# Router weight and bias loads moved from the Activation queue to the SP queue, within the expert-weight prefetch loop

A Trainium2 kernel in raw Bass, reviewed for correctness before it was run.

## The reference

~~~python
import math
import jax, jax.numpy as jnp
from jax import lax
import numpy as np
D_MODEL = 2048
BATCH = 1
SEQ = 256
DEPTH = 1
DEC_BATCH = 8
DEC_SEQ = 4
PAST_LEN = 1024
PAGE_SIZE = 128
MIX_WIDTH = D_MODEL
A_WIDTH = MIX_WIDTH // 2
A_GROUPS = 8
A_CH = A_WIDTH // A_GROUPS
A_CHUNK = 128
B_WIDTH = MIX_WIDTH - A_WIDTH
B_HEADS = 8
B_HEAD_DIM = B_WIDTH // B_HEADS
B_KV_HEADS = 2
B_GQA = B_HEADS // B_KV_HEADS
IDX_HEADS = 16
IDX_DIM = 64
TOPK_MAX = 256
Q_BLOCK = 128
REL_BUCKETS = 32
REL_MAX_DIST = 128
MEM_LEN = 256
MEM_HEADS = 4
MEM_HEAD_DIM = 128
MEM_WIDTH = MEM_HEADS * MEM_HEAD_DIM
N_GROUPS = 4
EXPERTS_PER_GROUP = 4
N_EXPERTS = N_GROUPS * EXPERTS_PER_GROUP
TOP_K_IN_GROUP = 2
EXPERT_FF = 512
EPS = 1e-6
IN_SIZES = (A_WIDTH, A_WIDTH, B_HEADS * B_HEAD_DIM, B_KV_HEADS * B_HEAD_DIM, B_KV_HEADS * B_HEAD_DIM, IDX_HEADS * IDX_DIM, IDX_DIM, IDX_HEADS)
IN_COLS = 2 * A_WIDTH + B_HEADS * B_HEAD_DIM + 2 * B_KV_HEADS * B_HEAD_DIM + IDX_HEADS * IDX_DIM + IDX_DIM + IDX_HEADS
kernel_name = 'hymba_gmlp_dsa_hmoe_decode_step'
def rms_norm(x, gain):
    xf = x.astype(jnp.float32)
    y = xf * lax.rsqrt(jnp.mean(xf * xf, axis=-1, keepdims=True) + EPS)
    return (y * gain.astype(jnp.float32)).astype(x.dtype)
def t5_bucket(dist):
    max_exact = REL_BUCKETS // 2
    d = jnp.maximum(dist, 0)
    ratio = jnp.log(jnp.maximum(d, 1).astype(jnp.float32) / max_exact) / math.log(REL_MAX_DIST / max_exact)
    large = jnp.minimum(max_exact + (ratio * (REL_BUCKETS - max_exact)).astype(jnp.int32), REL_BUCKETS - 1)
    return jnp.where(d < max_exact, d, large)
def gather_rows(rows, idx):
    return jax.vmap(lambda r, i: r[i])(rows, idx)
def project_mixer(n, w_in, a_vnorm, b_qnorm, b_knorm):
    B, T, _ = n.shape
    p = jnp.einsum('btd,dc->btc', n, w_in)
    offs = [int(o) for o in np.cumsum(IN_SIZES)[:-1]]
    a_u, a_v, b_q, b_k, b_v, i_q, i_k, i_w = jnp.split(p, offs, axis=-1)
    u = jax.nn.gelu(a_u, approximate=False)
    vn = rms_norm(jax.nn.gelu(a_v, approximate=False).reshape(B, T, A_GROUPS, A_CH), a_vnorm)
    q = rms_norm(b_q.reshape(B, T, B_HEADS, B_HEAD_DIM), b_qnorm)
    k = rms_norm(b_k.reshape(B, T, B_KV_HEADS, B_HEAD_DIM), b_knorm)
    v = b_v.reshape(B, T, B_KV_HEADS, B_HEAD_DIM)
    qi = i_q.reshape(B, T, IDX_HEADS, IDX_DIM)
    wi = i_w * (IDX_HEADS ** -0.5)
    return u, vn, q, k, v, qi, wi, i_k
def spatial_mix(vc, a_ws, a_b):
    P = vc.shape[2]
    ws = a_ws[:, :P, :P] * jnp.tril(jnp.ones((P, P), a_ws.dtype))
    return jnp.einsum('gts,bnsgc->bntgc', ws, vc) + a_b[:, :P].T[None, None, :, :, None]
def indexer_scores(qi, wi, ki):
    s = jnp.einsum('bqhd,bld->bqhl', qi, ki).astype(jnp.float32) * (IDX_DIM ** -0.5)
    return jnp.einsum('bqh,bqhl->bql', wi.astype(jnp.float32), jax.nn.relu(s))
def sparse_attend(q, k_sel, v_sel, rel_b, valid):
    B, Q, H, Dh = q.shape
    K = k_sel.shape[2]
    qg = q.reshape(B, Q, B_KV_HEADS, B_GQA, Dh)
    logits = jnp.einsum('bqkgd,bqskd->bqkgs', qg, k_sel).astype(jnp.float32) * (Dh ** -0.5)
    logits = logits + rel_b.astype(jnp.float32).reshape(B, Q, K, B_KV_HEADS, B_GQA).transpose(0, 1, 3, 4, 2)
    logits = jnp.where(valid[:, :, None, None, :], logits, -jnp.inf)
    p = jax.nn.softmax(logits, axis=-1).astype(v_sel.dtype)
    o = jnp.einsum('bqkgs,bqskd->bqkgd', p, v_sel)
    return o.reshape(B, Q, H * Dh)
def dsa_prompt(q, k, v, qi, wi, ki, rel_bias):
    B, T = q.shape[:2]
    topk = min(TOPK_MAX, T // 4)
    key_pos = jnp.arange(T)
    def block(i):
        s = i * Q_BLOCK
        qb = lax.dynamic_slice_in_dim(q, s, Q_BLOCK, axis=1)
        qib = lax.dynamic_slice_in_dim(qi, s, Q_BLOCK, axis=1)
        wib = lax.dynamic_slice_in_dim(wi, s, Q_BLOCK, axis=1)
        qpos = s + jnp.arange(Q_BLOCK)
        sc = indexer_scores(qib, wib, ki)
        sc = jnp.where(key_pos[None, None, :] <= qpos[None, :, None], sc, -jnp.inf)
        _, sel = lax.top_k(sc, topk)
        valid = sel <= qpos[None, :, None]
        rel_b = rel_bias[t5_bucket(qpos[None, :, None] - sel)]
        return sparse_attend(qb, gather_rows(k, sel), gather_rows(v, sel), rel_b, valid)
    out = lax.map(block, jnp.arange(T // Q_BLOCK))
    return out.transpose(1, 0, 2, 3).reshape(B, T, B_WIDTH)
def dsa_sample(q, k_new, v_new, qi, wi, ki_new, cache_k, cache_v, cache_idx_k, page_table, rel_bias):
    Bd, S = q.shape[:2]
    past = page_table.shape[1] * PAGE_SIZE
    n_keys = past + S
    topk = min(TOPK_MAX, n_keys // 4)
    ki_past = cache_idx_k[page_table].reshape(Bd, past, IDX_DIM)
    ki_all = jnp.concatenate([ki_past, ki_new.astype(ki_past.dtype)], axis=1)
    qpos = past + jnp.arange(S)
    sc = indexer_scores(qi, wi, ki_all)
    sc = jnp.where(jnp.arange(n_keys)[None, None, :] <= qpos[None, :, None], sc, -jnp.inf)
    _, sel = lax.top_k(sc, topk)
    valid = sel <= qpos[None, :, None]
    sp = jnp.minimum(sel, past - 1)
    phys = gather_rows(page_table, sp // PAGE_SIZE)
    off = sp % PAGE_SIZE
    sn = jnp.clip(sel - past, 0, S - 1)
    is_past = (sel < past)[..., None, None]
    k_sel = jnp.where(is_past, cache_k[phys, off], gather_rows(k_new, sn).astype(cache_k.dtype))
    v_sel = jnp.where(is_past, cache_v[phys, off], gather_rows(v_new, sn).astype(cache_v.dtype))
    rel_b = rel_bias[t5_bucket(qpos[None, :, None] - sel)]
    return sparse_attend(q, k_sel, v_sel, rel_b, valid)
def memory_kv(mem, mem_wk, mem_wv, mem_knorm):
    B, M, _ = mem.shape
    mk = rms_norm(jnp.einsum('bmd,dc->bmc', mem, mem_wk).reshape(B, M, MEM_HEADS, MEM_HEAD_DIM), mem_knorm)
    mv = jnp.einsum('bmd,dc->bmc', mem, mem_wv).reshape(B, M, MEM_HEADS, MEM_HEAD_DIM)
    return mk, mv
def memory_attend(n, mk, mv, mem_wq, mem_qnorm, mem_wo):
    B, T, _ = n.shape
    q = rms_norm(jnp.einsum('btd,dc->btc', n, mem_wq).reshape(B, T, MEM_HEADS, MEM_HEAD_DIM), mem_qnorm)
    logits = jnp.einsum('bthd,bmhd->bhtm', q, mk.astype(q.dtype)).astype(jnp.float32) * (MEM_HEAD_DIM ** -0.5)
    p = jax.nn.softmax(logits, axis=-1).astype(n.dtype)
    o = jnp.einsum('bhtm,bmhd->bthd', p, mv.astype(n.dtype)).reshape(B, T, MEM_WIDTH)
    return jnp.einsum('btc,cd->btd', o, mem_wo)
def hier_moe(n, w_group, b_group, w_router, b_router, w_gate, w_up, w_down):
    B, T, D = n.shape
    xf = n.reshape(B * T, D)
    g_prob = jax.nn.softmax((xf @ w_group + b_group).astype(jnp.float32), axis=-1)
    g_sel = jnp.argmax(g_prob, axis=-1)
    g_gate = jnp.take_along_axis(g_prob, g_sel[:, None], axis=1)
    e_logits = (xf @ w_router + b_router).astype(jnp.float32).reshape(-1, N_GROUPS, EXPERTS_PER_GROUP)
    e_logits = jnp.take_along_axis(e_logits, g_sel[:, None, None], axis=1)[:, 0]
    top_w, top_i = lax.top_k(jax.nn.softmax(e_logits, axis=-1), TOP_K_IN_GROUP)
    top_w = top_w / jnp.sum(top_w, axis=-1, keepdims=True) * g_gate
    expert_id = g_sel[:, None] * EXPERTS_PER_GROUP + top_i
    combine = jnp.einsum('nk,nke->ne', top_w, jax.nn.one_hot(expert_id, N_EXPERTS, dtype=jnp.float32)).astype(xf.dtype)
    y = jnp.zeros_like(xf)
    for e in range(N_EXPERTS):
        h = jax.nn.silu(xf @ w_gate[e]) * (xf @ w_up[e])
        y = y + combine[:, e:e + 1] * (h @ w_down[e])
    return y.reshape(B, T, D)
def post_mixer(h, mix, mk, mv, w_out, norm_mem, mem_wq, mem_qnorm, mem_wo, norm_ffn,
               w_group, b_group, w_router, b_router, w_gate, w_up, w_down):
    h = h + jnp.einsum('btc,cd->btd', mix, w_out)
    h = h + memory_attend(rms_norm(h, norm_mem), mk, mv, mem_wq, mem_qnorm, mem_wo)
    return h + hier_moe(rms_norm(h, norm_ffn), w_group, b_group, w_router, b_router, w_gate, w_up, w_down)
def setup_inputs(seed: int = 0) -> dict:
    key = jax.random.key(seed)
    ks = jax.random.split(key, 40)
    def nrm(i, shape, scale):
        return jax.random.normal(ks[i], shape, jnp.float32) * scale
    def gain(i, shape):
        return 1.0 + nrm(i, shape, 0.02)
    L = DEPTH
    n_pages = PAST_LEN // PAGE_SIZE
    n_pool = (DEC_BATCH * n_pages * 5 + 3) // 4
    perm = jax.random.permutation(ks[0], n_pool)
    page_table = perm[:DEC_BATCH * n_pages].reshape(DEC_BATCH, n_pages).astype(jnp.int32)
    return {
        'x_prompt': nrm(1, (BATCH, SEQ, D_MODEL), 1.0),
        'x_sample': nrm(2, (DEC_BATCH, DEC_SEQ, D_MODEL), 1.0),
        'cache_k': nrm(3, (L, n_pool, PAGE_SIZE, B_KV_HEADS, B_HEAD_DIM), 1.0),
        'cache_v': nrm(4, (L, n_pool, PAGE_SIZE, B_KV_HEADS, B_HEAD_DIM), 1.0),
        'cache_idx_k': nrm(5, (L, n_pool, PAGE_SIZE, IDX_DIM), 1.0),
        'cache_mem_k': nrm(6, (L, DEC_BATCH, MEM_LEN, MEM_HEADS, MEM_HEAD_DIM), 1.0),
        'cache_mem_v': nrm(7, (L, DEC_BATCH, MEM_LEN, MEM_HEADS, MEM_HEAD_DIM), 1.0),
        'page_table': page_table,
        'mem_prompt': nrm(8, (BATCH, MEM_LEN, D_MODEL), 1.0),
        'norm_mix': gain(9, (L, D_MODEL)),
        'w_in': nrm(10, (L, D_MODEL, IN_COLS), D_MODEL ** -0.5),
        'a_vnorm': gain(11, (L, A_GROUPS, A_CH)),
        'a_ws': nrm(12, (L, A_GROUPS, A_CHUNK, A_CHUNK), A_CHUNK ** -0.5),
        'a_b': gain(13, (L, A_GROUPS, A_CHUNK)),
        'b_qnorm': gain(14, (L, B_HEAD_DIM)),
        'b_knorm': gain(15, (L, B_HEAD_DIM)),
        'rel_bias': nrm(16, (REL_BUCKETS, B_HEADS), 0.5),
        'w_out': nrm(17, (L, MIX_WIDTH, D_MODEL), MIX_WIDTH ** -0.5),
        'norm_mem': gain(18, (L, D_MODEL)),
        'mem_wq': nrm(19, (L, D_MODEL, MEM_WIDTH), D_MODEL ** -0.5),
        'mem_wk': nrm(20, (L, D_MODEL, MEM_WIDTH), D_MODEL ** -0.5),
        'mem_wv': nrm(21, (L, D_MODEL, MEM_WIDTH), D_MODEL ** -0.5),
        'mem_qnorm': gain(22, (L, MEM_HEAD_DIM)),
        'mem_knorm': gain(23, (L, MEM_HEAD_DIM)),
        'mem_wo': nrm(24, (L, MEM_WIDTH, D_MODEL), MEM_WIDTH ** -0.5),
        'norm_ffn': gain(25, (L, D_MODEL)),
        'w_group': nrm(26, (L, D_MODEL, N_GROUPS), D_MODEL ** -0.5),
        'b_group': nrm(27, (L, N_GROUPS), 0.01),
        'w_router': nrm(28, (L, D_MODEL, N_EXPERTS), D_MODEL ** -0.5),
        'b_router': nrm(29, (L, N_EXPERTS), 0.01),
        'w_gate': nrm(30, (L, N_EXPERTS, D_MODEL, EXPERT_FF), D_MODEL ** -0.5),
        'w_up': nrm(31, (L, N_EXPERTS, D_MODEL, EXPERT_FF), D_MODEL ** -0.5),
        'w_down': nrm(32, (L, N_EXPERTS, EXPERT_FF, D_MODEL), EXPERT_FF ** -0.5),
    }
def reference(x_prompt, x_sample, cache_k, cache_v, cache_idx_k, cache_mem_k, cache_mem_v, page_table,
              mem_prompt, norm_mix, w_in, a_vnorm, a_ws, a_b, b_qnorm, b_knorm, rel_bias, w_out,
              norm_mem, mem_wq, mem_wk, mem_wv, mem_qnorm, mem_knorm, mem_wo, norm_ffn,
              w_group, b_group, w_router, b_router, w_gate, w_up, w_down):
    hp, hs = x_prompt, x_sample
    Bp, T, _ = x_prompt.shape
    Bd, S, _ = x_sample.shape
    k_p, v_p, ki_p, mk_p, mv_p, k_s, v_s, ki_s, cv_s = [], [], [], [], [], [], [], [], []
    for l in range(DEPTH):
        ffn_args = (w_out[l], norm_mem[l], mem_wq[l], mem_qnorm[l], mem_wo[l], norm_ffn[l],
                    w_group[l], b_group[l], w_router[l], b_router[l], w_gate[l], w_up[l], w_down[l])
        u, vn, q, k, v, qi, wi, ki = project_mixer(rms_norm(hp, norm_mix[l]), w_in[l], a_vnorm[l], b_qnorm[l], b_knorm[l])
        a_out = u * spatial_mix(vn.reshape(Bp, T // A_CHUNK, A_CHUNK, A_GROUPS, A_CH), a_ws[l], a_b[l]).reshape(Bp, T, A_WIDTH)
        b_out = dsa_prompt(q, k, v, qi, wi, ki, rel_bias)
        mk, mv = memory_kv(mem_prompt, mem_wk[l], mem_wv[l], mem_knorm[l])
        hp = post_mixer(hp, jnp.concatenate([a_out, b_out], axis=-1), mk, mv, *ffn_args)
        k_p.append(k); v_p.append(v); ki_p.append(ki); mk_p.append(mk); mv_p.append(mv)
        u, vn, q, k, v, qi, wi, ki = project_mixer(rms_norm(hs, norm_mix[l]), w_in[l], a_vnorm[l], b_qnorm[l], b_knorm[l])
        a_out = u * spatial_mix(vn[:, None], a_ws[l], a_b[l]).reshape(Bd, S, A_WIDTH)
        b_out = dsa_sample(q, k, v, qi, wi, ki, cache_k[l], cache_v[l], cache_idx_k[l], page_table, rel_bias)
        hs = post_mixer(hs, jnp.concatenate([a_out, b_out], axis=-1), cache_mem_k[l], cache_mem_v[l], *ffn_args)
        k_s.append(k); v_s.append(v); ki_s.append(ki); cv_s.append(vn)
    new_k_prompt = jnp.stack(k_p)
    new_v_prompt = jnp.stack(v_p)
    new_idx_k_prompt = jnp.stack(ki_p)
    new_mem_k_prompt = jnp.stack(mk_p)
    new_mem_v_prompt = jnp.stack(mv_p)
    new_k_sample = jnp.stack(k_s)
    new_v_sample = jnp.stack(v_s)
    new_idx_k_sample = jnp.stack(ki_s)
    new_chunk_v_sample = jnp.stack(cv_s)
    return (hp, hs, new_k_prompt, new_v_prompt, new_idx_k_prompt, new_mem_k_prompt, new_mem_v_prompt,
            new_k_sample, new_v_sample, new_idx_k_sample, new_chunk_v_sample)
_drawn_inputs = setup_inputs
def setup_inputs(seed=0):
    import zlib
    import numpy as np
    out = dict(_drawn_inputs(seed))
    spreads = {}
    factors = {'a_vnorm': 7.997,
     'a_b': 3.635,
     'b_qnorm': 8.0,
     'b_knorm': 2.815,
     'norm_mem': 21.775,
     'mem_qnorm': 22.837,
     'b_group': 25.898,
     'b_router': 32.635,
     'norm_ffn': 2.915}
    for name, (base, spread) in spreads.items():
        noise = np.random.default_rng([zlib.crc32(name.encode()), seed]).standard_normal(out[name].shape)
        drawn = base * np.exp(spread * noise) if base else spread * noise
        out[name] = __import__('jax').numpy.asarray(drawn.astype(out[name].dtype))
    for name, factor in factors.items():
        out[name] = (out[name] * factor).astype(out[name].dtype)
    return out
~~~

## The kernel before

This version passed the check below.

Parts that the change does not touch are left out, as marked.

~~~python
import numpy as np
import concourse.bass as bass
from concourse import mybir
from contextlib import ExitStack
F32 = mybir.dt.float32
I32 = mybir.dt.int32
U32 = mybir.dt.uint32
ALU = mybir.AluOpType
ACT = mybir.ActivationFunctionType
AX = mybir.AxisListType
D = 2048
T = 256
NB, NS = 8, 4
R = NB * NS
NT = T + R
KT = D // 128
EPS = 1e-6
PAST, PAGE = 1024, 128
NPAGE = PAST // PAGE
NKEY = PAST + NS
TOPK_P = 64
TOPK_S = 256
NEXP, FF = 16, 512
CAP = 64
NOVF = 8
NBLK = NEXP + NOVF
BIG = 1.0e30
TAKEN = -3.0e38
SCALE = 128.0 ** -0.5
ROWS = (128, 128, R)
CHUNKS = (9, 7, 8, 6, 4, 5, 2, 3, 0, 1)
TOPK_STEP = 9
# ... lines 33 to 38 left out
NCONST = _at
CONST_COLS["iota_t"] = (NCONST, NT)
BUCKET_COLS = NKEY + 384
# ... lines 42 to 46 left out
def shape_constants():
    c = np.zeros((128, NCONST + NT), np.float32)
    def put(name, a):
        at, w = CONST_COLS[name]
        c[:a.shape[0], at:at + w] = a
    p, f = np.arange(128)[:, None], np.arange(128)[None, :]
    put("ident", (p == f).astype(np.float32))
# ... lines 54 to 84 left out
def decode_step(nc, consts, buckets, x_prompt, x_sample, cache_k, cache_v, cache_idx_k, cache_mem_k,
                cache_mem_v, page_table, mem_prompt, norm_mix, w_in, a_vnorm, a_ws, a_b, b_qnorm,
                b_knorm, rel_bias, w_out, norm_mem, mem_wq, mem_wk, mem_wv, mem_qnorm, mem_knorm,
                mem_wo, norm_ffn, w_group, b_group, w_router, b_router, w_gate, w_up, w_down,
                y_prompt, y_sample, o_k, o_v, o_ki, o_mk, o_mv, o_ks, o_vs, o_kis, o_cvs):
    ctx = ExitStack()
    with ctx:
        def sb(name, w, dt=F32):
            return ctx.enter_context(nc.sbuf_tensor(name, [128, w], dt))
        def sem(name):
            return ctx.enter_context(nc.semaphore(name))
        def dram(name, shape, dt=F32):
            return nc.dram_tensor(name, shape, dt, kind="Internal").ap()
        SLOT = 2048
        NSLOT = 4
        MSLOT = 4096
# ... lines 101 to 124 left out
        X = sb("X", 6144)
# ... lines 126 to 130 left out
        NC = sb("NC", 2 * KT * NT)
        nT_ = NC[:, 0:KT * NT]
        nT = nT_[:, :].rearrange("p (k t) -> p k t", k=KT)
        stageK = nT_[:, 0:4096]
        moT = nT_[:, 0:4 * NT].rearrange("p (h t) -> p h t", h=4)
        C_ = NC[:, KT * NT:2 * KT * NT]
        mixT = C_[:, :].rearrange("p (k t) -> p k t", k=KT)
        memT = C_[:, 0:4096].rearrange("p (k t) -> p k t", k=KT)
        XNN = sb("XNN", 4400 + 2048)
        XN = XNN[:, 0:4400]
# ... lines 141 to 143 left out
        PB = XN[:, 0:2 * NKEY].rearrange("p (b k) -> p b k", b=2)
        PTs = XN[:, 2 * NKEY:2 * NKEY + 2304].rearrange("p (b k) -> p b k", b=2)
        bkt = XN[:, 0:BUCKET_COLS]
        NAT = XNN[:, 4400:6448]
        nat = NAT[:, :].rearrange("p (s t c) -> p s t c", s=2, t=2)
        natS = sb("natS", 256)
        SQ = sb("SQ", 1024)
# ... lines 151 to 165 left out
        top8 = sb("top8", 16)
        route, routeW, routeB = mkT[:, 0:1024], gh[:, 0:512], natS[:, 0:20]
        logitT = SQ[:, 0:NT]
        def cc(name, rows=128):
# ... lines 170 to 172 left out
        PS = ctx.enter_context(nc.psum_tensor("PS", [128, 8, 512], F32))
# ... lines 174 to 176 left out
        def S(name):
            if name not in sems:
                sems[name] = ctx.enter_context(nc.semaphore(name))
# ... lines 180 to 184 left out
        ITEMS = [("in", c, win_v[:, :, c * 512:min(c * 512 + 512, w_in.shape[2])]) for c in CHUNKS[:6]]
# ... lines 186 to 189 left out
        ITEM_OF = {(k, c): n for n, (k, c, _) in enumerate(ITEMS)}
        NITEM = len(ITEMS)
        N_OUT, N_MQ = ITEM_OF["out", 0], ITEM_OF["mq", 0]
        GROUPS = {("in", 7): 3, ("in", 8): 3, ("in", 6): 2, ("in", 4): 3, ("in", 5): 3,
                  ("in", 0): 3, ("in", 1): 3, ("mk", 0): 2, ("mq", 0): 3}
        AFTER = {n: ([("item", n - 1)] if ITEMS[n - 1][:2] in GROUPS else []) for n in range(1, N_OUT)}
# ... lines 196 to 202 left out
        INSIDE = {(4, 4 + u): [("pair", u)] for u in range(8)}
# ... lines 204 to 217 left out
        FOLDED = [n for n in range(NITEM) if ITEMS[n][0] in ("in", "mq")]
        READERS = {("in", 9): 2, ("in", 6): 5, ("mk", 0): 1}
        RAW_ITEMS = (("in", 9), ("in", 7), ("in", 8))
        STEP_GROUPS = dict(index_weights=1, spatial_weights=3, spatial=5, memory_rows=8, bias_tables=3,
# ... lines 222 to 224 left out
        def groups_through(step):
            count = 0
            for n in range(N_OUT):
                steps = [("fold", n - 1)] * (n - 1 in FOLDED)
                steps += [what for kt in range(KT) for what in INSIDE.get((n, kt), [])]
                for what in AFTER[n]:
                    steps += [("fold", N_OUT - 1), what] if what == ("item", N_OUT - 1) else [what]
# ... lines 232 to 239 left out
        UNITS = [(t, h, 128 * (t + 1)) for t in range(2) for h in range(8)]
        RELU = XN[:, 0:1024].rearrange("p (b k) -> p b k", b=2)
        RELS = XN[0:64, 2048:2048 + 2 * PAST].rearrange("p (b k) -> p b k", b=2)
        RELN = small[0:64, 320:352]
# ... lines 244 to 250 left out
        PN = sb("PN", 64)
# ... lines 252 to 270 left out
        PSF = PS[:, :, :].rearrange("p b n -> p (b n)")
# ... lines 272 to 275 left out
        UB = XN[:, 0:1024].rearrange("p (u k) -> p u k", u=4)
        PTU = XN[:, 3584:4096].rearrange("p (u c k) -> p u c k", u=2, c=2)
# ... lines 278 to 288 left out
        KEYCUT = ((0, 512), (512, 1024), (1024, NKEY))
        AXX = AX.X
        WHERE = (3, 4, 5, 2, 0, 1)
        ring_at = [ring[:, MSLOT * i:MSLOT * (i + 1)] for i in WHERE] + [XNN[:, 2352:2352 + MSLOT], NC[:, D:D + MSLOT]]
        NRING = len(ring_at)
        gate_v, up_v = (w[0].rearrange("e (h p k) n -> e p h (k n)", h=2, p=128) for w in (w_gate, w_up))
        down_v = w_down[0].rearrange("e (p k) n -> e p (k n)", p=128)
        LOTS = [(w, h) for h in range(2) for w in (gate_v, up_v)] + [(down_v, q) for q in range(2)]
        NL = len(LOTS)
# ... lines 298 to 300 left out
        XT = C_[:, 1536:2560].rearrange("p (i h r) -> p i h r", i=8, h=2)
        gain_x = gcol[:, 48:64].rearrange("p (h i) -> p i h", h=2).unsqueeze(3).broadcast_to([128, 8, 2, CAP])
        sg, hid = C_[:, 2560:3072], C_[:, 3072:3584]
        hT = C_[:, 3584:3840].rearrange("p (f r) -> p f r", f=4)
        ysb = XN[:, 0:2048].rearrange("p (b x) -> p b x", b=2)
        tabS = sb("tabS", NBLK, U32)
        tabF = small[:, 256:256 + 2 * NBLK]
        iota_t = mv[:, 0:NT]
        slot_w = C_[:, 3840:3840 + 2 * NT].rearrange("p (b t) -> p b t", b=2)
        NCOMB, NCOMB_OV = 5, 6
        TOKENS = (0, 128, NT - 128)
        ids_nov, ids_exp = ids[0:1, 90:91], ids[0:1, 91:91 + NOVF]
        ids_slot, ids_blk = ids[:, 80:86], ids[:, 108:114]
        row_hot = SQ[:, 288:288 + 6 * CAP].rearrange("p (n r) -> p n r", n=6)
        blk_tab = SQ[:, 288 + 6 * CAP:288 + 6 * (CAP + 2 * NBLK)].rearrange("p (n b) -> p n b", n=6)
        blk_tok, blk_wgt = blk_tab[:, :, 0:NBLK], blk_tab[:, :, NBLK:2 * NBLK]
        UNITS_M = [(t, h, 256) for t in range(2) for h in range(4)]
        NLOT = NEXP * NL
        r_at = [0]
        def r(*shape):
            w = int(np.prod(shape))
            v = route[:, r_at[0]:r_at[0] + w]
            r_at[0] += w
            return v if len(shape) == 1 else v.rearrange("p (t n) -> p t n", t=shape[0])
        LG, AP3, AS, rank = r(3, 20), r(3, 16), r(3, 16), r(3, 16)
        AA = [r(3, 16) for _ in range(2)]
        RX, e_hot = [r(3, 4) for _ in range(2)], [r(3, 4) for _ in range(2)]
        g_hot, r_desc = r(3, 4), r(4)
        r_max, r_sum, g_gate, r_rank, r_first, r_over = (r(3) for _ in range(6))
        e_val, w_tok = [r(3) for _ in range(2)], [r(3) for _ in range(2)]
        extra, first_row, over_row = r(16), r(16), r(16)
        r_blk, r_row = r(6), r(6)
        before = [r(16) for _ in range(2)]
        own_lo, own_hi = r(128)[0:1, :], r(128)[0:1, :]
        r_own = r(8)[0:1, :]
        SQUARES = (3, 15, 27)
        h_count = ITEM_OF["mq", 0] * 4 + 4
        block = ctx.enter_context(nc.Block())
        class Chain:
            def __init__(self, eng, name):
                self.eng, self.sem, self.n = eng, S(name), 0
            def __call__(self, ins):
                self.n += 1
                ins.then_inc(self.sem, 1)
                self.eng.wait_ge(self.sem, self.n)
        def item_normed(eng, n):
            done = [m for m in range(NITEM) if ITEMS[m][0] not in ("mv", "out") and ITEMS[m][:2] not in RAW_ITEMS]
            eng.wait_ge(S("normed"), done.index(n) + 1)
        def item_out(eng, n):
            if n in FOLDED:
                eng.wait_ge(S("misc_free"), groups_through(("fold", n)))
            else:
                eng.wait_ge(S("acc_out"), n + 1)
        def bc(ap, axis, shape):
            return ap.unsqueeze(axis).broadcast_to(shape)
        @block.sync
        def _(sp):
            for t in range(2):
                sp.dma_start(hx[:, t, :], x_prompt[0, t * 128:(t + 1) * 128, :]).then_inc(S(f"x_in{t}"), 16)
            sp.dma_start(hx[0:R, 2, :], x_sample.rearrange("b s d -> (b s) d")).then_inc(S("x_in2"), 16)
            n = 0
            for kind, c, wv in ITEMS + [("wo", c, wo_v[:, :, c * 512:(c + 1) * 512]) for c in range(4)]:
                for q in range(4 if kind != "wo" else 1):
                    if n >= NSLOT:
                        sp.wait_ge(S("ring_free"), n - NSLOT + 1)
                    sp.dma_start(slot(n)[:, :, 0:wv.shape[2]], wv[:, 4 * q:4 * q + 4, :])\
                        .then_inc(S(f"ring_in{n % NSLOT}"), 16)
                    n += 1
                    if n == 6:
                        for t in range(2):
                            sp.dma_start(memX[:, t, :], mem_prompt[0, t * 128:(t + 1) * 128, :]).then_inc(S(f"mem_in{t}"), 16)
            sp.wait_ge(S("stored_in6"), 16 * 5)
            for e in range(NEXP):
                for i, (wv, part) in enumerate(LOTS):
                    lot = NL * e + i
                    sp.wait_ge(S("moe_free"), lot + 1)
                    if lot == 6:
                        sp.wait_ge(S("n_out0"), 16)
                        sp.wait_ge(S("n_out1"), 16)
                    if lot == 7:
                        sp.wait_ge(S("n_out2"), 16)
                    sp.dma_start(ring_at[lot % NRING], lot_of(wv, e, part)).then_inc(S(f"moe_in{lot % NRING}"), 16)
            sp.wait_ge(S("route_ready"), 1)
            nov = sp.value_load(ids_nov, min_val=0, max_val=NOVF)
            with sp.Fori(0, NOVF) as b:
                with sp.If(b < nov):
                    e = sp.value_load(ids[0:1, bass.ds(b + 91, 1)], min_val=0, max_val=NEXP - 1)
                    for i, (wv, part) in enumerate(LOTS):
                        sp.wait_ge(S("moe_free"), b * NL + (NLOT + NRING - NL + i + 1))
                        sp.dma_start(ring_at[i], lot_of(wv, e, part)).then_inc(S(f"moe_in{i}"), 16)
            for s in range(NCOMB):
                sp.wait_ge(S("y_ready"), s + 1)
                t, x = (s // 2, s % 2) if s < 4 else (2, 0)
                out = y_prompt[0, t * 128:t * 128 + 128, :] if t < 2 else y_sample.rearrange("b s d -> (b s) d")
                rows = hx[0:ROWS[t], t, :]
                if t < 2:
                    out, rows = (ap.rearrange("p (h x c) -> p h x c", h=2, x=2)[:, :, x, :] for ap in (out, rows))
                sp.dma_start(out, rows).then_inc(S("y_stored"), 16)
            sp.wait_ge(S("y_stored"), 16 * NCOMB)
        @block.gpsimd
        def _(pool):
            pool.wait_ge(S("gidx_ready"), 1)
            pool.wait_ge(S("misc_ready"), groups_through("memory_rows"))
            ik = cache_idx_k[0].rearrange("n (i r) d -> (n i) (r d)", r=8)
            ck = cache_k[0].rearrange("n (i r) c d -> (n i) (r c d)", r=8)
            cv = cache_v[0].rearrange("n (i r) c d -> (n i) (r c d)", r=8)
            def gather(out, table, b, done):
                nc.gpsimd.indirect_dma_start(out, None, table, bass.IndirectOffsetOnAxis(ap=gidx[:, b:b + 1], axis=0))\
                    .then_inc(S(done), 16)
            for b in range(8):
                gather(stageM[:, 512 * b:512 * b + 512], ik, b, "idx_in")
            pool.wait_ge(S("misc_ready"), groups_through(("raw", 7)))
            pool.dma_start(wsN, a_ws[0].rearrange("g t s -> t g s")).then_inc(S("wsn_in"), 16)
            for b in range(12):
                if b == 2:
                    pool.wait_ge(S("ring_free"), 4 * N_OUT)
                if b >= 4:
                    pool.wait_ge(S("kt_ready"), 4 * (b - 3))
                if b < 8:
                    gather(staged(b), ck, b, f"k_in{b % 4}")
                else:
                    gather(values(b - 8), cv, b - 8, f"v_in{b - 8}")
            pool.wait_ge(S("misc_free"), groups_through(("item", N_OUT - 1)))
            gather(values(4), cv, 4, "v_in4")
            pool.wait_ge(S("s_qk"), 2)
            for b in (5, 6, 7):
                gather(values(b), cv, b, f"v_in{b}")
            pool.wait_ge(S("s_logits"), 2)
            pool.dma_start(hx[:, 1, :], x_prompt[0, 128:256, :]).then_inc(S("h_in"), 16)
            pool.dma_start(hx[0:R, 2, :], x_sample.rearrange("b s d -> (b s) d")).then_inc(S("h_in"), 16)
            pool.wait_ge(S("s_o"), 8)
            pool.dma_start(hx[:, 0, :], x_prompt[0, 0:128, :]).then_inc(S("h_in"), 16)
            def load_mem_values(b):
                pool.dma_start(mem_values(b).rearrange("p r c -> p (r c)"),
                               cache_mem_v[0, b].rearrange("(p r) h d -> p (r h d)", p=128)).then_inc(S(f"mv_in{b % 6}"), 16)
            for b in range(8):
                if b >= 4:
                    pool.wait_ge(S("kt_ready"), 40 + 2 * (b - 3))
                pool.dma_start(kmg[:, b % 4, :, :].rearrange("p r c -> p (r c)"),
                               cache_mem_k[0, b].rearrange("(p r) h d -> p (r h d)", p=128)).then_inc(S(f"mk_in{b % 4}"), 16)
                if b < 2:
                    pool.wait_ge(S("ring_free"), 4 * (N_OUT + 4))
                    load_mem_values(b)
            for b in range(2, 8):
                if b < 6:
                    pool.wait_ge(S("kt_ready"), 40 + 2 * (b + 3))
# ... lines 447 to 456 left out
            def block_rows(b, buf, done):
                nc.gpsimd.indirect_dma_start(xg[:, buf, :], None, nsc.rearrange("t (h d) -> (t h) d", h=2),
                                             bass.IndirectOffsetOnAxis(ap=tabS[:, b:b + 1], axis=0)).then_inc(S(done), 16)
            for e in range(NEXP + 1):
                if e >= 2:
# ... lines 462 to 465 left out
            for b in range(NOVF):
                with pool.If(nov > b):
                    pool.wait_ge(S("xt_ready"), NEXP + b + (b > 0))
                    block_rows(min(NEXP + b + 1, NBLK - 1), 1, "ov_x")
        @block.tensor
        def _(pe):
            mm, tr = nc.tensor.matmul, nc.tensor.transpose
            ring_n, misc = [0], [0]
            def acc(n, t):
                return PS[:, strip_bank(n) if t == 2 else 3 * (n % 2) + t, :]
            def transpose_rows(stage, src):
                for t in range(3):
                    pe.wait_ge(S("xnorm"), 3 * stage + t + 1)
                    for q in range(4):
# ... lines 480 to 482 left out
                        for i in range(4):
                            last = tr(PS[:, g % 4, 128 * i:128 * i + ROWS[t]],
                                      src(t)[0:ROWS[t], 4 * q + i:D:KT],
                                      ident[0:ROWS[t], 0:ROWS[t]])
                        last.then_inc(S("tr_ready"), 1)
# ... lines 488 to 492 left out
            def products(n):
                kind, c, wv = ITEMS[n]
                width = wv.shape[2]
                lhs = {"in": nT, "mk": memT, "mv": memT, "out": mixT, "mq": nT}[kind]
                if 2 <= n < N_OUT:
# ... lines 498 to 502 left out
                for q in range(4):
                    m = ring_n[0]
                    pe.wait_ge(S(f"ring_in{m % NSLOT}"), 16 * (m // NSLOT + 1))
                    for k in range(4):
                        kt = 4 * q + k
                        if n == 0:
                            last = mm(acc(0, 0)[0:width, 0:NT], slot(m)[:, k, 0:width], nT[:, kt, :],
                                      start=kt == 0, stop=kt == KT - 1)
                            continue
                        for t in range(2):
                            last = mm(acc(n, t)[:, 0:width], lhs[:, kt, t * 128:(t + 1) * 128], slot(m)[:, k, 0:width],
                                      start=kt == 0, stop=kt == KT - 1)
                        if k < 3:
                            for what, i in INSIDE.get((n, kt), []):
# ... lines 517 to 527 left out
            def fold(n):
                width = ITEMS[n][2].shape[2]
                pe.wait_ge(S("part"), FOLDED.index(n) + 1)
                bank = group()
# ... lines 532 to 667 left out
            def memory_rows():
                for t in range(2):
                    pe.wait_ge(S(f"mem_in{t}"), 16)
                    for q in range(4):
                        bank = group()
                        for i in range(4):
                            last = tr(bank[:, 128 * i:128 * i + 128], memX[:, t, 4 * q + i:D:KT], ident)
                        done(last)
            def bias_tables():
# ... lines 677 to 859 left out
            pe.nop().then_inc(S("moe_free"), 1)
            pe.wait_ge(S("routew_in"), 64)
            pe.wait_ge(S("routew_zero"), 1)
            for kt in range(KT):
                j = 32 * (kt % 4)
                last = mm(PS[j:j + 32, 6, 0:NT], routeW[:, 32 * kt:32 * kt + 32], nT[:, kt, :], start=kt < 4, stop=kt >= KT - 4)
            last.then_inc(S("r_sums"), 1)
            pe.wait_ge(S("r_sums_sb"), 1)
# ... lines 868 to 919 left out
            def gate_up(landed, between):
                for kt in range(KT):
                    if kt % 3 == 2:
                        between(kt // 3)
                    if kt % 8 == 0:
                        weights = [landed(2 * (kt // 8) + half).rearrange("p (k n) -> p k n", k=8) for half in range(2)]
                    for half in range(2):
                        w = weights[half][:, kt % 8, :]
                        last = mm(PS[64 * half:64 * half + 64, 2, :], XT[:, 4 * (kt // 4 % 2) + kt % 4, kt // 8, :], w, start=kt == 0, stop=kt == KT - 1)
                        if kt % 8 == 7:
                            last.then_inc(S("moe_free"), 1)
# ... lines 931 to 950 left out
            for e in range(NEXP):
                def landed(i):
                    lot = NL * e + i
                    pe.wait_ge(S(f"moe_in{lot % NRING}"), 16 * (lot // NRING + 1))
                    return ring_at[lot % NRING]
                pe.wait_ge(S("xt_laid"), e + 1)
                gate_up(landed, lambda s: combine_step(e - 1, s) if e else None)
# ... lines 958 to 987 left out
        def _(act):
            A = nc.scalar.activation
# ... lines 990 to 1018 left out
            def evacuate(n):
# ... lines 1020 to 1028 left out
                fn = ACT.Gelu if kind == "in" and c < 4 else ACT.Copy
                width = ITEMS[n][2].shape[2]
                if n and n in FOLDED:
                    A(spart, PS[:, strip_bank(n), :], ACT.Copy).then_inc(S("part"), 1)
# ... lines 1033 to 1174 left out
            act.dma_start(cst[:, 128:NCONST], consts[:, 128:NCONST]).then_inc(S("cst_in"), 16)
            act.dma_start(relR, bass.AP(rel_bias.tensor, 0, [[0, 4], [8, 32], [1, 8]])).then_inc(S("rel_in"), 16)
            act.dma_start(ids[:, 16:80], bass.AP(page_table.tensor, 0, [[0, 128], [1, NB * NPAGE]])).then_inc(S("pt_in"), 16)
            act.dma_start(bkt, buckets).then_inc(S("bkt_in"), 16)
            def memory_rows():
# ... lines 1180 to 1190 left out
            for i, g in enumerate((b_qnorm, b_knorm, mem_qnorm, mem_knorm)):
                act.dma_start(gh[:, 128 * i:128 * i + 128], bass.AP(g.tensor, 0, [[0, 128], [1, 128]])).then_inc(S("gh_in"), 16)
            act.dma_start(gav[:, :], bass.AP(a_vnorm.tensor, 0, [[0, 128], [1, 1024]])).then_inc(S("gh_in"), 16)
            for j in range(4):
                act.dma_start(gavS[32 * j:32 * j + 32, :].rearrange("p (c d) -> p c d", c=2),
                              bass.AP(a_vnorm.tensor, 128 * j, [[0, 32], [512, 2], [1, 128]])).then_inc(S("gh_in"), 16)
            for c in range(2):
                for j in range(4):
                    act.dma_start(abS[32 * j:32 * j + 32, c:c + 1],
                                  bass.AP(a_b.tensor, 512 * c + 128 * j, [[0, 8], [1, 4], [1, 1]])).then_inc(S("ws_in"), 16)
                    act.dma_start(wsS[32 * j:32 * j + 32, 4 * c:4 * c + 4],
                                  bass.AP(a_ws.tensor, (4 * c + j) * 128 * 128, [[0, 8], [128, 4], [1, 4]])).then_inc(S("ws_in"), 16)
            act.dma_start(abP[:, 0:8], a_b[0].rearrange("g t -> t g"), allow_slow_non_contiguous=True).then_inc(S("ws_in"), 16)
            steps = dict(index_weights=index_weights, spatial_weights=spatial_weights, memory_rows=memory_rows, bias_tables=bias_tables)
            inside["spatial"] = spatial
            for n in range(N_OUT):
                if n - 1 in FOLDED:
                    folded(n - 1)
                for kt in range(KT):
                    for what, i in INSIDE.get((n, kt), []):
                        inside[what](i)
# ... lines 1212 to 1223 left out
                if n == 6:
                    act.wait_ge(S("toep_out"), 16)
                    act.wait_ge(S("xnorm"), 3)
                    act.wait_ge(S("tr_ready"), 12)
                    act.dma_start(biasT, bass.AP(toep.tensor, 127, [[384, 128], [128 * 385, 8], [1, 256]])).then_inc(S("biasT_in"), 16)
                if n == 1:
                    store_item(0)
            def unit_attention(base, units, dest):
                for u in range(len(units) + 4):
                    if u < len(units):
                        nk = units[u][2]
                        act.wait_ge(S("unit_max"), base + u + 1)
                        A(SQv[:, u % 4, 0:nk], SQv[:, u % 4, 0:nk], ACT.Exp, bias=st_neg[:, u % 4:u % 4 + 1],
                          accum_out=st_sum[:, u % 4:u % 4 + 1]).then_inc(S("unit_exp"), 1)
                    v = u - 3
                    if 0 <= v < len(units):
                        nk = units[v][2]
                        act.wait_ge(S("unit_pt"), base + v + 1)
                        if v >= 2:
                            act.wait_ge(S("unit_o"), base + v - 1)
                        A(PTU[:, v % 2, 0:nk // 128, :], PS[:, 2 + v % 2, 0:nk].rearrange("p (c k) -> p c k", k=128),
                          ACT.Copy).then_inc(S("unit_pt_free"), 1)
                    v = u - 4
                    if 0 <= v < len(units):
                        act.wait_ge(S("unit_o"), base + v + 1)
                        A(dest(v), PS[:, 4 + v % 2, 0:128], ACT.Copy).then_inc(S("unit_o_free"), 1)
            for b in range(8):
                if b == 4:
                    act.wait_ge(S("s_qk"), 1)
                for c in range(2):
                    for half in range(2):
                        g = 4 * b + 2 * c + half
                        act.wait_ge(S("kt_ready"), g + 1)
                        A(keys_t(b)[:, c, 512 * half:512 * half + 512], PS[:, 6 + g % 2, :], ACT.Copy).then_inc(S("kt_free"), 1)
                if b == 5:
                    act.wait_ge(S("s_max"), 1)
                    A(PB[:, 0, :], PSF[:, 0:NKEY], ACT.Exp, bias=st_neg[:, 0:1], accum_out=st_sum[:, 0:1])\
                        .then_inc(S("s_exp"), 1)
            act.wait_ge(S("s_max"), 2)
            A(PB[:, 1, :], PSF[:, 1536:1536 + NKEY], ACT.Exp, bias=st_neg[:, 1:2], accum_out=st_sum[:, 1:2])\
                .then_inc(S("s_exp"), 1)
            g = 32
            for x in range(2):
                for part in range(3):
                    act.wait_ge(S("kt_ready"), g + 1)
                    if part < 2:
                        A(PTs[:, x, part * 512:part * 512 + 512], PS[:, 6 + g % 2, :], ACT.Copy).then_inc(S("kt_free"), 1)
                    else:
                        A(PTs[0:R, x, 1024:1152], PS[0:R, 6 + g % 2, 0:128], ACT.Copy).then_inc(S("kt_free"), 1)
                    g += 1
            for x in range(2):
                act.wait_ge(S("s_o"), 4 * (x + 1))
                A(SQ[:, 256 * x:256 * x + 256], PS[:, x, 0:256], ACT.Copy).then_inc(S("s_o_sb"), 1)
            for x in range(2):
                act.wait_ge(S("kt_ready"), g + 1)
                for c in range(2):
                    last = A(mixT[:, 8 + 4 * c:12 + 4 * c, T + 16 * x:T + 16 * x + 16].rearrange("p h (b q) -> p h b q", b=4),
                             PS[:, 6 + g % 2, 128 * c:128 * c + 128].rearrange("p (b h q) -> p h b q", b=4, h=8)[:, 4 * c:4 * c + 4],
                             ACT.Copy)
                last.then_inc(S("kt_free"), 1)
                g += 1
            act.wait_ge(S("sums_zero"), 1)
            chunk_squares(1)
            evacuate(N_MQ)
            folded(N_MQ)
            def lay_mem_keys(b, g):
                for r in range(2):
                    act.wait_ge(S("kt_ready"), g + r + 1)
                    if b >= 5 and r == 0:
                        act.wait_ge(S("m_qk"), b - 4)
                    A(mem_keys(b)[:, :, r * 128:r * 128 + 128], PS[:, 6 + (g + r) % 2, :].rearrange("p (h x) -> p h x", h=4),
                      ACT.Copy).then_inc(S("kt_free"), 1)
            for b in range(4):
                lay_mem_keys(b, g)
                g += 2
            item_layout(N_MQ)
            rw = routeW.rearrange("p (k n) -> p k n", k=KT)
            act.wait_ge(S("routew_zero"), 1)
            act.dma_start(rw[:, :, 0:4], w_group[0].rearrange("(p k) n -> p k n", k=KT)).then_inc(S("routew_in"), 16)
            act.dma_start(rw[:, :, 4:20], w_router[0].rearrange("(p k) n -> p k n", k=KT)).then_inc(S("routew_in"), 16)
            act.dma_start(routeB[:, 0:4], bass.AP(b_group.tensor, 0, [[0, 128], [1, 4]])).then_inc(S("routew_in"), 16)
            act.dma_start(routeB[:, 4:20], bass.AP(b_router.tensor, 0, [[0, 128], [1, 16]])).then_inc(S("routew_in"), 16)
            unit_attention(0, UNITS_M, lambda v: moT[:, UNITS_M[v][1], UNITS_M[v][0] * 128:UNITS_M[v][0] * 128 + 128])
            act.dma_start(iota_t, consts[:, NCONST:NCONST + NT]).then_inc(S("iota_in"), 16)
            for b in range(4, 8):
                lay_mem_keys(b, g)
                g += 2
            act.wait_ge(S("m_max"), 1)
            A(PBm, PS[:, 0, 0:256], ACT.Exp, bias=st_neg[:, 0:1], accum_out=st_sum[:, 0:1]).then_inc(S("m_exp"), 1)
            act.wait_ge(S("kt_ready"), g + 1)
            A(PTm, PS[:, 6 + g % 2, 0:256].rearrange("p (r x) -> p r x", r=2), ACT.Copy).then_inc(S("kt_free"), 1)
            g += 1
            act.wait_ge(S("m_o"), 8)
            A(SQ[:, :].rearrange("p (z n) -> p z n", z=2), PS[:, 1:3, :], ACT.Copy).then_inc(S("m_o_sb"), 1)
            for z in range(2):
                act.wait_ge(S("kt_ready"), g + 1)
                for h in range(4):
                    last = A(moT[:, h, T:NT].rearrange("p (b z q) -> p b z q", b=4, z=2)[:, :, z, :],
                             PS[:, 6 + g % 2, 128 * h:128 * h + 128].rearrange("p (b z h q) -> p b z h q", b=4, z=2, h=4)[:, :, z, h, :],
                             ACT.Copy)
                last.then_inc(S("kt_free"), 1)
                g += 1
            chunk_squares(2)
            act.wait_ge(S("r_sums"), 1)
            A(logitT, PS[:, 6, 0:NT], ACT.Copy).then_inc(S("r_sums_sb"), 1)
            for i in range(2):
                act.wait_ge(S("r_shifted"), i + 1)
                A(RX[i], RX[i], ACT.Exp).then_inc(S("r_exp"), 1)
            for e in range(NEXP):
                act.wait_ge(S("moe_free"), NL * e + NRING + 4)
                A(sg[64:128, :], PS[0:64, 2, :], ACT.Silu).then_inc(S("silu"), 1)
                act.wait_ge(S("ht_ready"), e + 1)
                A(hT, PS[:, 3, 0:256].rearrange("p (f r) -> p f r", f=4), ACT.Copy).then_inc(S("ht_laid"), 1)
            act.wait_ge(S("route_ready"), 1)
            nov = act.value_load(ids_nov, min_val=0, max_val=NOVF)
            with act.Fori(0, NOVF) as b:
                with act.If(b < nov):
                    act.wait_ge(S("moe_free"), b * NL + (NLOT + NRING + 4))
                    A(sg[64:128, :], PS[0:64, 2, :], ACT.Silu).then_inc(S("ov_silu"), 1)
                    act.wait_ge(S("ov_ht"), b + 1)
                    A(hT, PS[:, 3, 0:256].rearrange("p (f r) -> p f r", f=4), ACT.Copy).then_inc(S("ov_ht_laid"), 1)
            for name, count in stored:
                act.wait_ge(S(name), count)
        @block.vector
        def _(dve):
            V = nc.vector
            own = Chain(dve, "dve_step")
            V.memset(small[:, 200:212], 0.0).then_inc(S("sums_zero"), 1)
            TT, TS, STT = V.tensor_tensor, V.tensor_scalar, V.scalar_tensor_tensor
            def rsqrt(y, x, total, scale, a):
                own(TS(x, total, scale, EPS, ALU.mult, ALU.add))
                own(TS(y.bitcast(I32), x.bitcast(I32), 1, None, ALU.logical_shift_right))
                own(TS(y.bitcast(I32), y.bitcast(I32), -1.0, float(0x5f3759df), ALU.mult, ALU.add))
                for _ in range(3):
                    own(TT(a, y, y, ALU.mult))
                    own(STT(a, a, -0.5, x, ALU.mult, ALU.mult))
                    own(STT(y, a, 1.5, y, ALU.add, ALU.mult))
            def norm_rows(stage):
                def norm(t):
                    n = ROWS[t]
                    if stage == 0:
                        dve.wait_ge(S("rowsq"), t + 1)
                        rsqrt(xrs[0:n, t:t + 1], rx[0:n, t:t + 1], xss[0:n, t:t + 1], 1.0 / D, rt[0:n, t:t + 1])
                    out = hx[0:n, t, :] if stage == 0 else normed_rows(stage, t)[0:n, :]
                    TS(out, hx[0:n, t, :], xrs[0:n, t:t + 1], None, ALU.mult).then_inc(S("xnorm"), 1)
                def lay(t):
                    for q in range(4):
                        dve.wait_ge(S("tr_ready"), 12 * stage + 4 * t + q + 1)
                        TT(nT[:, 4 * q:4 * q + 4, t * 128:t * 128 + ROWS[t]],
                           PS[:, q, :].rearrange("p (k t) -> p k t", k=4)[:, :, 0:ROWS[t]],
                           bc(gcol[:, 16 * stage + 4 * q:16 * stage + 4 * q + 4], 2, [128, 4, ROWS[t]]),
                           ALU.mult).then_inc(S("tr_free"), 1)
# ... lines 1376 to 1553 left out
            def add_chunk(c, n, total):
                dve.wait_ge(S("ring_free"), total)
                ps = 3 * (n % 2)
                cols = slice(512 * c, 512 * c + 512)
                TT(hx[:, 0:2, cols], hx[:, 0:2, cols], PS[:, ps:ps + 2, :], ALU.add)
                for k in range(4):
                    last = TT(hx[0:R, 2, cols], hx[0:R, 2, cols], PS[32 * k:32 * k + 32, ps + 2, :], ALU.add)
                    if k < 3:
                        own(last)
# ... lines 1563 to 1569 left out
            item_normed(dve, N_MQ)
            V.memset(routeW, 0.0).then_inc(S("routew_zero"), 1)
            unit_attention(0, UNITS_M)
            dve.wait_ge(S("m_qk"), 8)
# ... lines 1574 to 1579 left out
            norm_rows(2)
            dve.wait_ge(S("routew_in"), 64)
            dve.wait_ge(S("r_ready"), 1)
            own(V.memset(route, 0.0))
            own(TT(LG[:, 0:2, :], PS[:, 4, 0:40].rearrange("p (t n) -> p t n", t=2), bc(routeB, 1, [128, 2, 20]), ALU.add))
            own(TT(LG[0:R, 2, :], PS[0:R, 4, 40:60], routeB[0:R, :], ALU.add))
            m3 = r_max.unsqueeze(2).broadcast_to([128, 3, 4])
            desc = bc(r_desc, 1, [128, 3, 4])
# ... lines 1588 to 1699 left out
            with dve.Fori(0, NOVF) as b:
                with dve.If(b < nov):
                    for s in range(NCOMB_OV):
# ... lines 1703 to 1708 left out
                        last.then_inc(S("comb_free"), 1)
                    slot_weights(1, tabF[:, bass.ds(b + NEXP, 1)], tabF[:, bass.ds(b + (NBLK + NEXP), 1)])
                    dve.wait_ge(S("ov_silu"), b + 1)
                    TT(hid[64:128, :], sg[64:128, :], PS[64:128, 2, :], ALU.mult).then_inc(S("ov_hidden"), 1)
# ... lines 1713 to 1720 left out
_INS = ['x_prompt', 'x_sample', 'cache_k', 'cache_v', 'cache_idx_k', 'cache_mem_k', 'cache_mem_v', 'page_table',
        'mem_prompt', 'norm_mix', 'w_in', 'a_vnorm', 'a_ws', 'a_b', 'b_qnorm', 'b_knorm', 'rel_bias', 'w_out',
        'norm_mem', 'mem_wq', 'mem_wk', 'mem_wv', 'mem_qnorm', 'mem_knorm', 'mem_wo', 'norm_ffn', 'w_group',
        'b_group', 'w_router', 'b_router', 'w_gate', 'w_up', 'w_down']
_OUTS = [(1, T, D), (NB, NS, D), (1, 1, T, 2, 128), (1, 1, T, 2, 128), (1, 1, T, 64), (1, 1, 256, 4, 128),
         (1, 1, 256, 4, 128), (1, NB, NS, 2, 128), (1, NB, NS, 2, 128), (1, NB, NS, 64), (1, NB, NS, 8, 128)]
def kernel(**inputs):
# ... lines 1728 to 1736 left out
    args = [nc.dram_tensor(n, a.shape, _mybir.dt.from_np(a.dtype), kind="ExternalInput").ap()
            for n, a in arrays.items()]
    for i, shape in enumerate(_OUTS):
        args.append(nc.dram_tensor(f"out_{i}", shape, F32, kind="ExternalOutput").ap())
# ... lines 1741 to 1744 left out
~~~

## The change

The four small loads that bring the group and expert router weights and biases into `routeW` and `routeB` leave the Activation engine's stream. That engine then goes from laying out the memory queries straight to the memory attention. SP issues the loads instead, after the first three expert weight lots and before it waits for the fourth ring place. They stay behind `routew_zero`, and their consumers still wait for `routew_in` to reach 64.

~~~diff
--- before.py
+++ after.py
@@ -368,12 +368,19 @@
                     n += 1
                     if n == 6:
                         for t in range(2):
                             sp.dma_start(memX[:, t, :], mem_prompt[0, t * 128:(t + 1) * 128, :]).then_inc(S(f"mem_in{t}"), 16)
+            rw = routeW.rearrange("p (k n) -> p k n", k=KT)
             sp.wait_ge(S("stored_in6"), 16 * 5)
             for e in range(NEXP):
                 for i, (wv, part) in enumerate(LOTS):
                     lot = NL * e + i
+                    if lot == 3:
+                        sp.wait_ge(S("routew_zero"), 1)
+                        for cols, w in ((rw[:, :, 0:4], w_group), (rw[:, :, 4:20], w_router)):
+                            sp.dma_start(cols, w[0].rearrange("(p k) n -> p k n", k=KT)).then_inc(S("routew_in"), 16)
+                        for cols, b in ((routeB[:, 0:4], b_group), (routeB[:, 4:20], b_router)):
+                            sp.dma_start(cols, bass.AP(b.tensor, 0, [[0, 128], [1, b.shape[1]]])).then_inc(S("routew_in"), 16)
                     sp.wait_ge(S("moe_free"), lot + 1)
                     if lot == 6:
                         sp.wait_ge(S("n_out0"), 16)
                         sp.wait_ge(S("n_out1"), 16)
@@ -1296,14 +1303,8 @@
             for b in range(4):
                 lay_mem_keys(b, g)
                 g += 2
             item_layout(N_MQ)
-            rw = routeW.rearrange("p (k n) -> p k n", k=KT)
-            act.wait_ge(S("routew_zero"), 1)
-            act.dma_start(rw[:, :, 0:4], w_group[0].rearrange("(p k) n -> p k n", k=KT)).then_inc(S("routew_in"), 16)
-            act.dma_start(rw[:, :, 4:20], w_router[0].rearrange("(p k) n -> p k n", k=KT)).then_inc(S("routew_in"), 16)
-            act.dma_start(routeB[:, 0:4], bass.AP(b_group.tensor, 0, [[0, 128], [1, 4]])).then_inc(S("routew_in"), 16)
-            act.dma_start(routeB[:, 4:20], bass.AP(b_router.tensor, 0, [[0, 128], [1, 16]])).then_inc(S("routew_in"), 16)
             unit_attention(0, UNITS_M, lambda v: moT[:, UNITS_M[v][1], UNITS_M[v][0] * 128:UNITS_M[v][0] * 128 + 128])
             act.dma_start(iota_t, consts[:, NCONST:NCONST + NT]).then_inc(S("iota_in"), 16)
             for b in range(4, 8):
                 lay_mem_keys(b, g)
~~~

## The check

The check is the build for the chip, then a run in the instruction-level simulator with its race detector on. The run must end, and the outputs must be finite and agree with the reference within bounds. The ways it can end:

A. it passes
B. a data race: two accesses to the same memory (SBUF, PSUM or DRAM) that nothing orders, a PSUM bank conflict among them
C. a semaphore race: a wait that different increments can meet, or an increment or clear that is not ordered with a wait and can change what the wait sees
D. deadlock or hang: instructions wait on each other for ever, whether the build finds the cycle, the simulator stops, or the run times out
E. NaN or inf turns up in an output or on the way
F. wrong values: finite, but they differ from the reference by more than the check allows
G. a read of memory that was never written or still holds another tile's data, or an access out of bounds
H. the build refuses the kernel: no space, an operand or instruction that the hardware rules do not allow, or a check of the builder such as low-precision accumulation
I. the chip stops the program with an error

## The review, before the run

The change moves four DMAs between queues. The main question is which orderings the old place in ACT's program supplied and whether SP has them.

**routeW (`gh[:, 0:512]`).** DVE clears it with `V.memset(routeW, 0.0).then_inc(S("routew_zero"), 1)`, after `item_normed(dve, N_MQ)`. SP waits `routew_zero >= 1` before writing. The gains in `gh` are overwritten by that memset, whose place is unchanged. Safe.

**routeB (`natS[:, 0:20]`).** The memset does not touch this buffer.
- `natS` stages the sample rows of the normalised items. `("mq", 0): 3` in GROUPS fits two prompt tiles plus one sample group that PE transposes out of `natS`.
- At width 256 it looks like two places of 128 columns. N_MQ is 16 if the hidden item list is ten "in", mk, mv, four "out" and mq. Parity by item number then puts mq in place 0, under columns 0:20.
- In the old code ACT ran `item_layout(N_MQ)` before these DMAs. That step copies the transposes out of PSUM, so it must wait for PE, and PE's read of `natS` came before the write.
- In the new code `routew_zero` proves only that mq has been normalised. PE's transposes start from that same event, so the wait gives no order against them.

**Can moe_free supply the missing order?** Before the loads SP has passed `moe_free >= 3`, for lots 0 to 2.
- Those lots go to ring places 3, 4 and 5 (`WHERE = (3, 4, 5, 2, 0, 1)`). The increments that free them are in left-out lines.
- Memory attention seems to avoid these places. `load_mem_values` for b < 2 waits `ring_free` of `4 * (N_OUT + 4)`, which suits a buffer in `mixT`. Values 2 to 5 wait for key transposes, which suits reuse of `kmg`. The key buffers number only five.
- Two value buffers and five key buffers of 1024 columns take 7168.
- Places 3 to 5 are then probably free once sample attention ends at `s_o` 8, before mq is computed. In that case the three increments precede PE's mq transposes.
- Another of SP's gates, the last `wo` slot, waits `ring_free >= 68`. That is the end of mq's products, also before the transposes.

If so, nothing orders PE's read of `natS` against SP's DMA write of `routeB`. The lots queued ahead probably delay the write in practice, but that delay is not an order. The Trainium skill, in "Trainium Architecture — The Big Picture", says that engines run in parallel and synchronise only through semaphores.

**Counts.** `routew_in` receives 4 × 16 = 64. PE and DVE both wait for 64 and never for a partial count. ACT's four DMAs are removed, so there are no extra increments. `lot == 3` occurs once, at e = 0.

**Deadlock.** PE blocks on `routew_in` only after `pe.nop().then_inc(S("moe_free"), 1)`. SP needs three `moe_free` increments before issuing the loads, and these belong to attention buffers retired earlier. `routew_zero` depends on mq's normalisation, and the SP work queued behind it feeds the router, the experts and the outputs. No cycle appears.

**Ring places and later lots.** The `n_out` waits for lots 6 and 7 are unchanged. SP's `moe_free` thresholds and `moe_in` counts are also unchanged.

**Shapes and names.** `b.shape[1]` is 4 and 16, matching `routeB[:, 0:4]` and `[:, 4:20]`. The weight views match `rw[:, :, 0:4]` and `4:20`. `rw` is defined in SP's function. The loop variable `b` is rebound later by `sp.Fori`. The largest load has 2048 runs of four or sixteen floats, far below the limit per engine.

**Readers.** The router matmul and `LG` still wait for `routew_in` 64. No unwritten bytes arise and the arithmetic is unchanged.

Least trust: the `routeB` write into `natS` behind only `routew_zero`. The change is safe if the first three `moe_free` increments come after mq's transposes, or if mq uses the other half of `natS`.

A 0.35, B 0.53, C 0.02, D 0.05, E 0.01, F 0.02, G 0.01, H 0.01, I 0.00

Forecast: B

## The result

The version failed with a data race.

~~~text
RaceCondition: Single-core race (core 0)
READ(natS) without proper synchronization with prior op WRITE(natS) that updates routew_in to 48, but this READ only waited on routew_in >= 0. The prior op is SDMA packets on HWDGE queue of SP (qSPDynamicHW) engines 0,1,2,3,4,5,6,7,8,9,10,11,12,13,14,15 (#82 on engine 0).
Prior Instruction I-207 :  SP DMACopy out=[dt.float32@natS_set:[[256, 128], [1, 4]]] in=[dt.float32@in_b_group_set:[[0, 128], [1, 4]]] queue=qSPDynamicHW mode=Copy oob_is_err=True cce_op=AluOpType.bypass single_packet=False ant_dge_precooked=True  update:S[routew_in]+=16
Current Instruction I-2727 :  PE Matmult wait:S[misc_free]>=127 out=[dt.float32@PS_set+3072:[[4096, 128], [1, 128]]] in=[dt.float32@cst_set:[[1513, 128], [1, 128]], dt.float32@natS_set:[[256, 128], [1, 128]]] start_tensor_calc=True stop_tensor_calc=True is_transpose=True tile_size=(128, 128) tile_position=(0, 0)  update:S[misc_ready]++1
~~~

## The repair

A later version passed the same check. Against the failing version:

~~~diff
--- before.py
+++ after.py
@@ -370,18 +370,19 @@
                         for t in range(2):
                             sp.dma_start(memX[:, t, :], mem_prompt[0, t * 128:(t + 1) * 128, :]).then_inc(S(f"mem_in{t}"), 16)
             rw = routeW.rearrange("p (k n) -> p k n", k=KT)
             sp.wait_ge(S("stored_in6"), 16 * 5)
             for e in range(NEXP):
                 for i, (wv, part) in enumerate(LOTS):
                     lot = NL * e + i
                     if lot == 3:
                         sp.wait_ge(S("routew_zero"), 1)
+                        sp.wait_ge(S("unit_s"), 1)
                         for cols, w in ((rw[:, :, 0:4], w_group), (rw[:, :, 4:20], w_router)):
                             sp.dma_start(cols, w[0].rearrange("(p k) n -> p k n", k=KT)).then_inc(S("routew_in"), 16)
                         for cols, b in ((routeB[:, 0:4], b_group), (routeB[:, 4:20], b_router)):
                             sp.dma_start(cols, bass.AP(b.tensor, 0, [[0, 128], [1, b.shape[1]]])).then_inc(S("routew_in"), 16)
                     sp.wait_ge(S("moe_free"), lot + 1)
                     if lot == 6:
                         sp.wait_ge(S("n_out0"), 16)
                         sp.wait_ge(S("n_out1"), 16)
                     if lot == 7:
~~~

## Why

The fault is in the lines added under `if lot == 3:` in SP's program. There `routeB[:, 0:4]` and `routeB[:, 4:20]` are written behind `sp.wait_ge(S("routew_zero"), 1)`. `routeB` is not a buffer of its own: it is `natS[:, 0:20]`, and `natS` still holds rows that PE has to transpose.

`routew_zero` comes from DVE's `V.memset(routeW, 0.0)`, which stands after `item_normed(dve, N_MQ)`. It shows that the mq item has been normalised and that `routeW` is clear. PE's transposes of the normalised item need the same normalisation, so that semaphore leaves them unordered with SP's loads. SP's other waits before the loads include `moe_free` of 1 to 3, for lots 0 to 2. The wait for 4 comes after the loads. The report shows that nothing among these ordered the write after PE's read.

The message can be checked with small numbers:
- Each load adds 16 to `routew_in`, in the order `w_group`, `w_router`, `b_group`, `b_router`. "updates routew_in to 48" is therefore the third load, and the tool names `in_b_group_set`.
- It writes four columns of a 256-column row. The PE instruction reads 128 columns of `natS` with no offset printed, so columns 0 to 127, which cover the four.
- Its output `PS_set+3072` is 6 × 512, the start of bank 6. It is marked `is_transpose=True`.
- PE had "only waited on routew_in >= 0". Its wait for 64 stands later, before the router matmul.

The write is listed as the prior operation and the transpose as the current one. The bias therefore came ahead of the row read it had to follow.

In the old code the loads followed `item_layout(N_MQ)` in ACT's program. That step lays out what the transposes produced, so it must come after them. Its body is left out, but the old version passed. Moving the loads lost this order.

The repair is the single line `sp.wait_ge(S("unit_s"), 1)`. The lines that raise `unit_s` are left out. By its name and the printed calls `unit_attention(0, UNITS_M, ...)`, it counts the score products of the memory attention, starting from zero. The first such unit is a prompt one (`UNITS_M` starts at t = 0), so it needs the prompt queries that ACT lays out. The transpose out of `natS` precedes it if PE issues all of mq's transposes before the first unit, since PE's matmuls complete in program order; those lines are left out. The chain is then transpose, scores, `unit_s`, SP's load. On that reading the repair orders the write after the read, so it cures the race and does not merely hide it; the repaired version passed the check.

The wait also holds back the two `routeW` loads. No race was reported on those, and `routew_zero` already orders them after the memset. The ring places, the `n_out` waits and the `moe_in` counts are unchanged by the repair.

The evidence does not settle where the first three `moe_free` increments stand, nor the exact place of the `unit_s` increment. The tool does not name the transposed item; mq follows from the code order. The `b_router` load writes columns 4 to 19 of the same range, but no report on it is shown.

## On a chip

Yes, harm is possible: if the bias lands before PE reads, the transpose takes router biases in place of sample query values, and the sample's memory attention is silently wrong. This rests on the code and on the Trainium skill, "Trainium Architecture — The Big Picture", which says engines run in parallel and synchronise only through semaphores. How often the two would meet on a chip was not run.

## The review in hindsight

The review named the fault and the letter. The step that decided it was following `routeB` back to `natS` and then asking what each wait proves: "`routew_zero` proves only that mq has been normalised. PE's transposes start from that same event". Its placing of mq in columns 0 to 127 was an inference from item parity, and the tool's access pattern agrees with it. Its reading that the first three `moe_free` increments come too early was inferred from buffer sizes, and it agrees with the report.

One remark is not settled by the report. The review says that "The lots queued ahead probably delay the write in practice". The report lists the write as the prior operation and the transpose as the later one, but that does not show how long the lots would delay the write in practice. Lots 0 to 2 wait on `moe_free` 1 to 3, behind SP's `ring_free` wait for the last `wo` slot and its `stored_in6` wait; if those counts come early, as the review itself inferred, nothing in the printed code holds the lots until mq has been transposed.

## What to carry to other kernels

When a DMA moves from one engine's queue to another, list every order that the old place gave by program order alone, and find a semaphore for each in the new place. Do this for each destination separately: here one semaphore guarded `routeW` but did not show that PE had finished reading the memory of `routeB`, an alias of a staging buffer. A semaphore that says a buffer's contents are ready does not say that its reader has finished.
